# A change to a kernel

A Trainium2 kernel in Tile. Each change is traced through the code before it is run; then its result is given, and at the end why.

## The inputs

From the reference program:

~~~python
D_MODEL = 1024
BATCH = 1
SEQ = 512
DEPTH = 2
CHUNK = 64
Q_BLOCK = 128
D_MIX = D_MODEL
N_GROUPS = 4
GROUP_WIDTH = D_MIX // N_GROUPS
HEAD_DIM = 64
GROUP_HEADS = GROUP_WIDTH // HEAD_DIM
MLA_Q_LORA = D_MODEL // 4
MLA_KV_LORA = D_MODEL // 8
MLA_NOPE = HEAD_DIM
MLA_ROPE = HEAD_DIM // 2
MLA_V = HEAD_DIM
ROPE_BASE = 10000.0
DIFF_QK = HEAD_DIM // 2
IDX_HEADS = 8
IDX_DIM = 32
TOPK_MAX = 256
CONV_WIDTH = 3
NUM_BUCKETS = 32
MAX_DISTANCE = 128
N_BIAS_HEADS = 2 * GROUP_HEADS + GROUP_HEADS
NORM_EPS = 1e-6
NEG = -1e30
IN_COLS = sum(w for _, w in IN_SPLITS)
DEPTH_2 = 1
MIX_WIDTH = D_MODEL
N_HEADS = MIX_WIDTH // HEAD_DIM
N_HEADS_B = N_HEADS // 4
N_HEADS_A = N_HEADS - N_HEADS_B
WIDTH_A = N_HEADS_A * HEAD_DIM
WIDTH_B = N_HEADS_B * HEAD_DIM
DILATED_PATTERNS = ((128, 1), (512, 4), (2048, 16))
DIL_BLOCK = 128
MOBA_BLOCK = 256
MOBA_TOPK = 3
MOBA_QCHUNK = 64
N_MEM = 256
CROSS_HEADS = 4
CROSS_HEAD_DIM = D_MODEL // CROSS_HEADS
REL_BUCKETS = 32
def setup_inputs(seed=0):
    out = dict(first_inputs(seed))
    for name, value in second_inputs(seed + 1).items():
        if name != "x":
            out[name + "_2"] = value
    return out
def setup_inputs(seed=0):
    import zlib
    import numpy as np
    out = dict(_drawn_inputs(seed))
    spreads = {}
    factors = {'mla_qa_g': 8.0,
     'mla_kva_g': 7.48,
     'g_out_b_2': 3.321,
     'g_cross_2': 8.0,
     'g_mem_2': 8.0,
     'g_ffn2_2': 3.751}
    for name, (base, spread) in spreads.items():
        noise = np.random.default_rng([zlib.crc32(name.encode()), seed]).standard_normal(out[name].shape)
        drawn = base * np.exp(spread * noise) if base else spread * noise
        out[name] = __import__('jax').numpy.asarray(drawn.astype(out[name].dtype))
    for name, factor in factors.items():
        out[name] = (out[name] * factor).astype(out[name].dtype)
    return out
~~~

## The kernel

This version passes the check below. Parts that the changes do not touch are left out, as marked.

~~~python
import math
from contextlib import ExitStack
import numpy as np
import concourse.bass as bass
import concourse.tile as tile
from concourse import mybir
F32 = mybir.dt.float32
F32R = mybir.dt.float32r
I32 = mybir.dt.int32
AF = mybir.ActivationFunctionType
OP = mybir.AluOpType
AX = mybir.AxisListType
PSUM = bass.MemoryType.PSUM
DRAM = bass.MemoryType.DRAM
P = 128
S = 512
D = 1024
KT = 8
DEPTH = 2
DFF = 2816
FT = DFF // P
NMEM = 256
EPS = 1e-6
NEG = -1e30
WCH = 1024
UPITCH = 640
UCOPY = 37
_GC = {}
# ... lines 29 to 34 left out
NG = _n
YORDER = (2, 3, 0, 1, 6, 7, 4, 5)
class Net:
    def __init__(self, tc, es, A, out):
        self.tc, self.nc, self.A, self.out = tc, tc.nc, A, out
        nc = self.nc
        pool = lambda **k: es.enter_context(tc.tile_pool(**k))
# ... lines 42 to 47 left out
        self.pj = pool(name="pj", bufs=3, space=PSUM)
        self.sc = pool(name="sc", bufs=2, space=PSUM)
        self.pt = pool(name="pt", bufs=2, space=PSUM)
        self.pv = pool(name="pv", bufs=1, space=PSUM)
        self.dr = pool(name="dr", bufs=1, space=DRAM)
        self.nw, self.wmod = 0, 0
        self.banks = []
        self.ident = self.cst.tile([P, P], F32, name="ident")
        self.gain = self.cst.tile([P, NG], F32, name="gain")
        self.ones = self.cst.tile([P, 2], F32, name="ones")
# ... lines 58 to 60 left out
    def g(self, name, i=0):
        c = _GC[name][0] + i
        return self.gain[:, c:c + 1]
    def urgent(self, offset=2500):
        return self.tc.high_priority(offset=offset)
    def wload(self, src, pool=None, tag="w"):
        nc = self.nc
        n = src.shape[1]
        with self.urgent(6000):
            raw = self.wr.tile([P, WCH], F32, name="raw", tag="raw")
            w = WCH if pool is None else n
            h = (pool or self.wp).tile([P, w], F32R, name="wh", tag=tag + "h")
            l = (pool or self.wp).tile([P, w], F32R, name="wl", tag=tag + "l")
            nc.sync.dma_start(raw[:, :n], src)
            nc.scalar.activation(h[:, :n], raw[:, :n], AF.Copy)
            self.nw += 1
            eng = nc.vector if self.wmod and self.nw % self.wmod == 0 else nc.gpsimd
            eng.tensor_tensor(l[:, :n], raw[:, :n], h[:, :n], op=OP.subtract)
        return h, l
    def mm3(self, ps, a, b, start, stop):
        nc = self.nc
        nc.tensor.matmul(ps, a[0], b[0], start=start, stop=False)
        nc.tensor.matmul(ps, a[0], b[1], start=False, stop=False)
        nc.tensor.matmul(ps, a[1], b[0], start=False, stop=stop)
    def pbank(self):
        p = self.banks.pop(0) if self.banks else "pj"
        return getattr(self, p).tile([P, S], F32, name=p, tag=p)
    def proj(self, src, xs, n=S):
        ps = self.pbank()
        kts = len(xs)
        w = None
        for k in range(kts):
            if k % 8 == 0:
                w = self.wload(src[:, k * P:min(kts, k + 8) * P])
            c = slice((k % 8) * P, (k % 8 + 1) * P)
            self.mm3(ps[:, :n], (w[0][:, c], w[1][:, c]), (xs[k][0][:, :n], xs[k][1][:, :n]), k == 0, k == kts - 1)
        return ps
    def proj_tok(self, srcs, xs, width, evac, toks=4):
        ws = [self.wload(s) for s in srcs]
        kc = srcs[0].shape[1] // width
        for t in range(toks):
            ps = self.pbank()
            tt = slice(t * P, (t + 1) * P)
            for k in range(len(xs)):
                w = ws[k // kc]
                c = slice((k % kc) * width, (k % kc + 1) * width)
                self.mm3(ps[:, :width], (xs[k][0][:, tt], xs[k][1][:, tt]), (w[0][:, c], w[1][:, c]),
                         k == 0, k == len(xs) - 1)
            evac(t, ps)
    def rstd(self, w, n):
        nc = self.nc
        y = self.sm.tile([P, 16], F32, name="rsy", tag="rsy")
        t = self.sm.tile([P, 16], F32, name="rst", tag="rst")
        yy, tt = y[:, :n], t[:, :n]
        nc.vector.tensor_scalar(tt.bitcast(I32), w.bitcast(I32), 1, None, op0=OP.arith_shift_right)
        nc.vector.tensor_scalar(yy.bitcast(I32), tt.bitcast(I32), -1.0, float(0x5F3759DF - 0x400000 - 2 ** 31),
                                op0=OP.mult, op1=OP.add)
        for _ in range(3):
            nc.vector.tensor_tensor(tt, yy, yy, op=OP.mult)
# ... lines 120 to 122 left out
    def sums(self, ps, c0, tiles, toks=4):
        for t in range(toks):
            for i, q in enumerate(tiles):
                self.nc.tensor.matmul(ps[:, c0 + t:c0 + t + 1], q[:, t * P:(t + 1) * P], self.ones[:, 0:1],
                                      start=i == 0, stop=i == len(tiles) - 1)
    def meaneps(self, ps, n, dim):
        v = self.sm.tile([P, 16], F32, name="rsv", tag="rsv")
        self.nc.vector.tensor_scalar(v[:, :n], ps, 0.5 / dim, 0.5 * EPS, op0=OP.mult, op1=OP.add)
        return v
    def bank(self, pj=False):
        if pj:
            return self.pj.tile([P, S], F32, name="pj", tag="pj")
        return self.pv.tile([P, S], F32, name="pv", tag="pv")
    def bcast(self, r, c0, toks=4, pj=False):
        ps = self.bank(pj)
        for t in range(toks):
            self.nc.tensor.transpose(ps[:, t * P:(t + 1) * P], r[:, c0 + t:c0 + t + 1].to_broadcast([P, P]), self.ident)
        return ps
    def rows(self, r, c0=0, toks=4, pool=None):
        ps = self.bcast(r, c0, toks)
        R = (pool or self.ev).tile([P, S], F32, name="R", tag="R", bufs=1)
        self.nc.scalar.activation(R[:, :toks * P], ps[:, :toks * P], AF.Copy)
        return R
    def square(self, acc, src, first, dve, scale=None, n=S):
        nc = self.nc
        kw = {} if scale is None else dict(scale=scale)
        if first:
            nc.scalar.activation(acc[:, :n], src, AF.Square, **kw)
        else:
            q = self.ev.tile([P, S], F32, name="sq", tag="sq", bufs=1)
            nc.scalar.activation(q[:, :n], src, AF.Square, **kw)
            eng = nc.vector if dve else nc.gpsimd
            eng.tensor_tensor(acc[:, :n], acc[:, :n], q[:, :n], op=OP.add)
    def acc(self, name="acc"):
        return self.ev.tile([P, S], F32, name=name, tag=name, bufs=1)
    def norm(self, acc, dim=D, toks=4, pj=False):
        ps = self.bank(pj)
        self.sums(ps, 0, acc if isinstance(acc, list) else [acc], toks)
        v = self.meaneps(ps[:, :toks], toks, dim)
        return self.rstd(v[:, :toks], toks)
    def xsplit(self, src, gcol, n=S, eng=None, cst=None):
        nc = self.nc
        h = self.xhl.tile([P, S], F32R, name="xh", tag="xh")
        l = self.xhl.tile([P, S], F32R, name="xl", tag="xl")
        sc = gcol if cst is None else cst
        nc.scalar.activation(h[:, :n], src, AF.Copy, scale=sc)
        nc.vector.scalar_tensor_tensor(l[:, :n], src, sc, h[:, :n], op0=OP.mult, op1=OP.subtract)
        return h, l
    def hl(self, h, l, src, sub=None):
        nc = self.nc
        nc.scalar.activation(h, src, AF.Copy)
        (sub or nc.gpsimd).tensor_tensor(l, src, h, op=OP.subtract)
    def evt(self, tag="ev", bufs=3, pool=None):
        return (pool or self.ev).tile([P, S], F32, name=tag, tag=tag, bufs=bufs)
    def evac_hl(self, ps, R, h, l, scale=None):
        nc = self.nc
        t = self.evt()
        n = h.shape[1]
        if scale is None:
            nc.vector.tensor_tensor(t[:, :n], ps[:, :n], R[:, :n], op=OP.mult)
        else:
            nc.vector.scalar_tensor_tensor(t[:, :n], ps[:, :n], scale, R[:, :n], op0=OP.mult, op1=OP.mult)
        self.hl(h, l, t[:, :n])
    def xload(self, src, pool=None):
        t = self.evt() if pool is None else self.evt("xo", 2, pool)
        self.nc.sync.dma_start(t, src)
        return t
    def attn_pools(self, es, qk, v, npt):
        tc = self.tc
        pool = lambda **k: es.enter_context(tc.tile_pool(reuse_waits="tile", **k))
        self.ap = pool(name="ap", bufs=1)
        self.qkp = pool(name="qkp", bufs=qk)
        self.vp = pool(name="vp", bufs=v)
        self.st = pool(name="st", bufs=4)
        self.tp = pool(name="tp", bufs=3)
        self.pts = []
        for half, n in enumerate(npt):
            ts = []
            for i in range(n):
                hl = [self.ap.tile([P, 2 + 2 * half, 256], F32R, name=f"pt{c}{half}{i}") for c in "hl"]
                for t in hl:
                    self.nc.vector.memset(t[:, 1 + 2 * half, 0:P].bitcast(F32), 0.0)
                ts.append(hl)
            self.pts.append(ts)
        self.npt = 0
    def next_pt(self):
        self.npt += 1
        return [ts[self.npt % len(ts)] for ts in self.pts]
    def strip(self, dram, h, mask):
        nc = self.nc
        t = self.tp.tile([P, S], F32, name="strip", tag="strip")
        a = dram[:]
        nc.sync.dma_start(t, bass.AP(tensor=a.tensor, offset=a.offset + h * UCOPY * UPITCH + 127,
                                     ap=[[UPITCH - 32, 4], [UPITCH - 1, 32], [1, S]]))
        if mask:
            nc.gpsimd.memset(t[0:64, 448:512], NEG)
        return t
    def logits(self, q, k, r0, nr, qt):
        kn = P * (qt + 1)
        n = max(256, kn)
        ps = self.sc.tile([P, S], F32, name="sc", tag="sc")
        rr = slice(r0, r0 + nr)
        qq = slice(qt * P, (qt + 1) * P)
        self.mm3(ps[:, :n], (q[0][rr, qq], q[1][rr, qq]), (k[0][rr, :n], k[1][rr, :n]), True, True)
        return ps, kn
    def softmax(self, ps, kn, bias):
        nc = self.nc
        st = self.st.tile([P, S], F32, name="st", tag="st")
        nm = self.sm.tile([P, 2], F32, name="nm", tag="nm", bufs=8)
        nc.vector.tensor_tensor_reduce(st[:, :kn], ps[:, :kn], bias, -1.0, 3e38, OP.add, OP.min, nm[:, 0:1])
        nc.scalar.activation(st[:, :kn], st[:, :kn], AF.Exp, bias=nm[:, 0:1], scale=-1.0, accum_out=nm[:, 1:2])
        return st, nm
    def recip(self, nm):
        r = self.sm.tile([P, 1], F32, name="rl", tag="rl", bufs=8)
        self.nc.vector.reciprocal(r, nm[:, 1:2])
        return r
    def transp(self, st, qt, pt):
        nc = self.nc
        ps = self.pt.tile([P, S], F32, name="pt", tag="pt")
        kn = P * (qt + 1)
        for k in range(qt + 1):
            nc.tensor.transpose(ps[:, k * P:(k + 1) * P], st[:, k * P:(k + 1) * P], self.ident)
        v = ps[:, :kn].rearrange("p (a b) -> p a b", b=P)
        h, l = (t[:, 0:qt + 1, P * (qt % 2):P * (qt % 2 + 1)] for t in pt[qt // 2])
        nc.scalar.activation(h, v, AF.Copy)
        nc.vector.tensor_tensor(l, v, h, op=OP.subtract)
    def pvmul(self, pt, V, h):
        nc = self.nc
        ps = self.pv.tile([P, S], F32, name="pv", tag="pv")
        for half in range(2):
            n = 2 + 2 * half
            for k in range(n):
                w = V[:, k, h].rearrange("p a d -> p (a d)")
                for i in range(2):
                    nc.tensor.matmul(ps[:, 256 * half:256 * half + 256], w, pt[half][i][:, k],
                                     start=k == 0 and i == 0, stop=k == n - 1 and i == 1)
        return ps
    def pvout(self, ps, o, half, gate=False):
        nc = self.nc
        rr = slice(64 * half, 64 * half + 64)
        t = self.evt("po", 2, self.ap)
        nc.scalar.activation(t[rr], ps[64:P], AF.Copy)
        if gate:
            nc.vector.tensor_tensor(t[rr], ps[0:64], t[rr], op=OP.add)
            nc.gpsimd.tensor_tensor(o[rr], o[rr], t[rr], op=OP.mult)
        else:
            nc.vector.tensor_tensor(o[rr], ps[0:64], t[rr], op=OP.add)
    def head(self, q, k, r0, nr, bias, V, h, o, half, gate=False):
        nc = self.nc
        pt = self.next_pt()
        for qt in range(4):
            ps, kn = self.logits(q, k, r0, nr, qt)
            st, nm = self.softmax(ps, kn, bias(qt))
            r = self.recip(nm)
            nc.vector.tensor_scalar(st[:, :kn], st[:, :kn], r, None, op0=OP.mult)
            self.transp(st, qt, pt)
        ps = self.pvmul(pt, V, h)
        self.pvout(ps, o, half, gate)
    def vsplit(self, V, t, ps, heads, rcol=None, width=64):
        nc = self.nc
        v = ps[:, :heads * 64].rearrange("p (a d) -> p a d", a=heads)
        with self.urgent():
            if rcol is None:
                nc.scalar.activation(V[:, t, :, 0, :], v, AF.Copy)
                nc.vector.tensor_tensor(V[:, t, :, 1, :], v, V[:, t, :, 0, :], op=OP.subtract)
            else:
                nc.scalar.activation(V[:, t, :, 0, :], v, AF.Copy, scale=rcol)
                nc.vector.scalar_tensor_tensor(V[:, t, :, 1, :], v, rcol, V[:, t, :, 0, :], op0=OP.mult, op1=OP.subtract)
    def vtile(self):
        return self.vp.tile([P, 4, 4, 2, 64], F32R, name="V", tag="V")
    def qkt(self, name="qk"):
        t = self.qkp.tile([P, 2, S], F32R, name=name, tag="qk")
        return t[:, 0, :], t[:, 1, :]
    def qkproj(self, src, xs, R, scale=None):
        ps = self.proj(src, xs)
        h, l = self.qkt()
        with self.urgent():
            self.evac_hl(ps, R, h, l, scale)
        return h, l
    def bias_table(self, rel, oneh, add, heads, name):
        nc = self.nc
        rb = self.sm.tile([32, 16], F32, name="rb", tag="rb", bufs=1)
        nc.sync.dma_start(rb[:, :heads], rel)
        d0 = self.dr.tile([heads, UPITCH], F32, name=name + "u")
        for c0, c1 in ((0, 512), (512, UPITCH)):
# ... lines 308 to 310 left out
            ps = self.bank()
            nc.tensor.matmul(ps[:heads, :n], rb[:, :heads], oh[0:32, :n], start=True, stop=True)
            u = self.evt()
            if add is None:
                nc.vector.tensor_copy(u[:heads, :n], ps[:heads, :n])
            else:
                nc.sync.dma_start(u[:heads, :n], add[:, c0:c1])
                nc.vector.tensor_tensor(u[:heads, :n], ps[:heads, :n], u[:heads, :n], op=OP.add)
            nc.sync.dma_start(d0[:, c0:c1], u[:heads, :n])
        d1 = self.dr.tile([heads, UCOPY, UPITCH], F32, name=name)
# ... lines 321 to 323 left out
    def gate(self, src, xs, R, G):
        nc = self.nc
        ps = self.proj(src, xs)
        with self.urgent():
            nc.vector.tensor_tensor(G, ps, R, op=OP.mult)
            th = self.evt("gv", 2)
            nc.scalar.activation(th, G, AF.Tanh, scale=0.5)
            nc.vector.scalar_tensor_tensor(G, th, 1.0, G, op0=OP.add, op1=OP.mult)
    def layer(self, l, xs, acc, xold, nxt):
        with ExitStack() as es:
            return self._layer(es, l, xs, acc, xold, nxt)
    def _layer(self, es, l, xs, acc, xold, nxt):
        nc, A, tc = self.nc, self.A, self.tc
        self.attn_pools(es, 10, 2, (2, 1))
        self.gp = es.enter_context(tc.tile_pool(name="gp", bufs=8, reuse_waits="tile"))
        ap, evt = self.ap, self.evt
        W = A["w_in"][l]
        lam0 = 0.8 - 0.6 * math.exp(-0.3 * l)
        self.banks = ["pj", "pj", "pj", "sc", "sc", "pt", "pt"]
        r = self.norm(acc)
        R = self.rows(r)
        zmask = ap.tile([P, S], F32, name="zmask")
        nc.gpsimd.memset(zmask, 0.0)
        nc.gpsimd.memset(zmask[0:64, 448:512], NEG)
        rope = ap.tile([P, S], F32, name="rope")
        nc.sync.dma_start(rope, A["rope"])
        tabc = lambda t: (lambda qt: t[:, 384 - P * qt:512])
        gtile = lambda: self.gp.tile([P, S], F32, name="G", tag="G")
        qkpair = lambda t: (t[:, 0], t[:, 1])
        if l == 0:
            self.tab1 = self.bias_table(A["rel1"], A["oneh1"], None, 12, "tab1")
        Vb = self.vtile()
        self.proj_tok([A["w_bv"][l, i] for i in range(2)], xs, 256,
                      lambda t, ps: self.vsplit(Vb, t, ps, 4, r[:, t:t + 1]))
        qb, kb = [], []
        for j in range(2):
            qb.append(self.qkproj(W[3 + 2 * j], xs, R, 32 ** -0.5))
            kb.append(self.qkproj(W[4 + 2 * j], xs, R))
        lp = ap.tile([P, 4, 32], F32, name="lp")
        nc.sync.dma_start(lp, A["lam"][l:l + 1].to_broadcast([P, 4, 32]))
        lt = ap.tile([P, 2, 32], F32, name="lt")
        nc.vector.tensor_tensor(lt, lp[:, 0::2], lp[:, 1::2], op=OP.mult)
        ls = ap.tile([P, 4], F32, name="ls")
        nc.vector.tensor_reduce(ls[:, 0:2], lt, axis=AX.X, op=OP.add)
        nc.scalar.activation(ls[:, 0:2], ls[:, 0:2], AF.Exp)
        nc.vector.tensor_tensor(ls[:, 2:3], ls[:, 1:2], ls[:, 0:1], op=OP.subtract)
        nc.vector.tensor_scalar(ls[:, 2:3], ls[:, 2:3], -lam0, None, op0=OP.add)
        nlam = ls[:, 2:3]
        oB = [self.gp.tile([P, S], F32, name="o", tag="o", bufs=2) for _ in range(2)]
        for h in range(4):
            T = [tabc(self.strip(self.tab1, 2 * h + m, True)) for m in range(2)]
            pt = self.next_pt()
            for qt in range(4):
                e = []
                for m in range(2):
                    ps, kn = self.logits(qb[h // 2], kb[h // 2], 32 * (2 * (h % 2) + m), 32, qt)
                    e.append(self.softmax(ps, kn, T[m](qt)))
                r0, r1 = self.recip(e[0][1]), self.recip(e[1][1])
                nc.vector.tensor_tensor(r1, r1, nlam, op=OP.mult)
                s0, s1 = e[0][0][:, :kn], e[1][0][:, :kn]
                nc.gpsimd.tensor_scalar(s0, s0, r0, 1.0, op0=OP.mult, op1=OP.mult)
                nc.vector.scalar_tensor_tensor(s0, s1, r1, s0, op0=OP.mult, op1=OP.add)
                self.transp(e[0][0], qt, pt)
            self.pvout(self.pvmul(pt, Vb, h), oB[h // 2], h % 2)
        qi = [self.qkproj(W[m], xs, R) for m in range(2)]
        ps = self.proj(W[2], xs)
        ki = self.qkp.tile([P, 2, S], F32R, name="ki", tag="qk")
        kr = gtile()
        wi = ap.tile([P, 4, 8], F32, name="wi")
        with self.urgent():
            t = evt()
            nc.vector.tensor_tensor(t, ps, R, op=OP.mult)
            nc.scalar.activation(ki[0:32, 0], t[0:32], AF.Copy)
            nc.vector.tensor_tensor(ki[0:32, 1], t[0:32], ki[0:32, 0], op=OP.subtract)
            for gq in range(1, 4):
                nc.gpsimd.dma_start(ki[32 * gq:32 * gq + 32], ki[0:32])
            pw = self.bank(True)
            for q in range(4):
                nc.tensor.transpose(pw[:, 8 * q:8 * q + 8], t[32:40, q * P:(q + 1) * P], self.ident[32:40, 32:40])
            nc.vector.tensor_scalar(wi[:].rearrange("p a b -> p (a b)"), pw[:, 0:32], 1.0 / 16, None, op0=OP.mult)
            u = evt()
            nc.vector.tensor_tensor(kr[64:96], t[64:96], rope[64:96], op=OP.mult)
            nc.vector.tensor_tensor(u[64:96], t[96:P], rope[96:P], op=OP.mult)
            nc.vector.tensor_tensor(kr[64:96], kr[64:96], u[64:96], op=OP.add)
        sel = [None] + [ap.tile([P, P * (qt + 1)], F32, name=f"sel{qt}") for qt in (1, 2, 3)]
        m8 = ap.tile([P, 8], F32, name="m8")
        kk = qkpair(ki)
        for qt in (1, 2, 3):
            a = sel[qt]
            for h in range(8):
                ps, kn = self.logits(qi[h // 4], kk, 32 * (h % 4), 32, qt)
                s = self.st.tile([P, S], F32, name="st", tag="st")
                nc.scalar.activation(s[:, :kn], ps[:, :kn], AF.Relu)
                nc.vector.scalar_tensor_tensor(a, s[:, :kn], wi[:, qt, h:h + 1],
                                               zmask[:, 384 - P * qt:512] if h == 0 else a, op0=OP.mult, op1=OP.add)
        cq = [gtile() for j in range(3)]
        sq = [evt() for j in range(3)]
        for j in range(3):
            ps = self.proj(W[7 + j], xs)
            with self.urgent():
                nc.vector.tensor_tensor(cq[j], ps, R, op=OP.mult)
                nc.scalar.activation(sq[j], cq[j], AF.Square)
        with self.urgent(1000):
            ps = self.bank(True)
            self.sums(ps, 0, sq[0:2])
            self.sums(ps, 4, sq[2:3])
            v = self.sm.tile([P, 16], F32, name="rsv", tag="rsv")
            nc.vector.tensor_scalar(v[:, 0:4], ps[:, 0:4], 0.5 / 256, 0.5 * EPS, op0=OP.mult, op1=OP.add)
            nc.vector.tensor_scalar(v[:, 4:8], ps[:, 4:8], 0.5 / 128, 0.5 * EPS, op0=OP.mult, op1=OP.add)
            rl = self.rstd(v[:, :8], 8)
        G = [None] * 8
        def gates(ms):
            for m in ms:
                G[m] = gtile()
                self.gate(W[14 + m], xs, R, G[m])
        gates((2, 3))
        cn = []
        for j in range(3):
            if j != 1:
                Rl = self.bcast(rl, 4 * (j // 2), pj=True)
            gcol = self.g(f"qa{l}", j) if j < 2 else self.g(f"kva{l}")
            nc.vector.scalar_tensor_tensor(cq[j], cq[j], gcol, Rl, op0=OP.mult, op1=OP.mult)
            h, lo = self.qkt()
            self.hl(h, lo, cq[j])
            cn.append((h, lo))
        gates((0, 1))
        ps = self.pv.tile([P, S], F32, name="pv", tag="pv")
        for j in range(2):
            q = evt("po", 2, self.ap)
            nc.scalar.activation(q, oB[j], AF.Square)
            for t in range(4):
                nc.tensor.matmul(ps[:, 8 * j + 2 * t:8 * j + 2 * t + 2], q[:, t * P:(t + 1) * P], self.half2, start=True, stop=True)
        v = self.meaneps(ps[:, 0:16], 16, 64)
        rs = self.rstd(v[:, :16], 16)
        for j in range(2):
            ex = evt("po", 2, self.ap)
            nc.vector.tensor_copy(ex[:].rearrange("p (a d) -> p a d", d=64),
                                  rs[:, 8 * j:8 * j + 8].unsqueeze(2).to_broadcast([P, 8, 64]))
            ps = self.pv.tile([P, S], F32, name="pv", tag="pv")
            for t in range(4):
                nc.tensor.transpose(ps[:, t * P:(t + 1) * P], ex[:, t * P:(t + 1) * P], self.ident)
            nc.vector.scalar_tensor_tensor(oB[j], oB[j], self.g(f"sub{l}"), ps, op0=OP.mult, op1=OP.mult)
            nc.gpsimd.tensor_tensor(G[2 + j], G[2 + j], oB[j], op=OP.mult)
        wkv = self.wload(A["w_ukv"][l])
        kA = [self.qkp.tile([P, 2, S], F32R, name="kA", tag="qk") for i in range(4)]
        for i in range(4):
            nc.scalar.activation(kA[i][64:96, 0], kr[64:96], AF.Copy)
            nc.gpsimd.tensor_tensor(kA[i][64:96, 1], kr[64:96], kA[i][64:96, 0], op=OP.subtract)
        for i in range(2):
            psk = self.pj.tile([P, S], F32, name="pj", tag="pj")
            c = slice(i * P, (i + 1) * P)
            self.mm3(psk, (wkv[0][:, c], wkv[1][:, c]), cn[2], True, True)
            with self.urgent():
                for j in range(2):
# ... lines 478 to 481 left out
        for t in range(4):
            ps = self.pj.tile([P, S], F32, name="pj", tag="pj")
            tt = slice(t * P, (t + 1) * P)
            self.mm3(ps[:, :256], (cn[2][0][:, tt], cn[2][1][:, tt]), (wkv[0][:, 256:512], wkv[1][:, 256:512]), True, True)
            self.vsplit(Va, t, ps, 4)
        wq = self.wload(A["w_uq"][l])
        qA = []
        for h in range(4):
            ps = self.pj.tile([P, S], F32, name="pj", tag="pj")
            for k in range(2):
                c = slice((k * 4 + h) * P, (k * 4 + h + 1) * P)
                self.mm3(ps, (wq[0][:, c], wq[1][:, c]), cn[k], k == 0, k == 1)
            qh = self.qkt()
            with self.urgent():
                t, u = evt(), evt()
                nc.vector.scalar_tensor_tensor(t[0:96], ps[0:96], 96 ** -0.5, rope[0:96], op0=OP.mult, op1=OP.mult)
                nc.vector.scalar_tensor_tensor(u[64:96], ps[96:P], 96 ** -0.5, rope[96:P], op0=OP.mult, op1=OP.mult)
                nc.vector.tensor_tensor(t[64:96], t[64:96], u[64:96], op=OP.add)
                self.hl(qh[0][0:96], qh[1][0:96], t[0:96])
            qA.append(qh)
        for h in range(4):
            self.head(qA[h], qkpair(kA[h]), 0, 96, tabc(zmask), Va, h, G[h // 2], h % 2, True)
        for qt in (1, 2, 3):
            a = sel[qt]
# ... lines 506 to 513 left out
        for j in range(2):
            qc.append(self.qkproj(W[10 + 2 * j], xs, R, 0.125))
            kc.append(self.qkproj(W[11 + 2 * j], xs, R))
        gates((4, 5))
        for h in range(4):
            T = self.strip(self.tab1, 8 + h, True)
            def bias(qt):
                s = T[:, 384 - P * qt:512]
                if qt == 0:
                    return s
                b = self.st.tile([P, S], F32, name="bs", tag="bs", bufs=1)
                nc.gpsimd.tensor_tensor(b[:, :P * (qt + 1)], s, sel[qt], op=OP.add)
                return b[:, :P * (qt + 1)]
            self.head(qc[h // 2], kc[h // 2], 64 * (h % 2), 64, bias, Vc, h, G[4 + h // 2], h % 2, True)
        for j in range(2):
            y = gtile()
# ... lines 530 to 533 left out
            u = ap.tile([P, S + 2], F32, name="cu", tag="cu", bufs=1)
            with self.urgent():
                nc.vector.tensor_tensor(y, psh, y, op=OP.mult)
                nc.gpsimd.memset(u[:, 0:2], 0.0)
                nc.gpsimd.tensor_tensor(u[:, 2:], y, R, op=OP.mult)
            nc.gpsimd.tensor_scalar(y, u[:, 0:S], self.g(f"conv{l}", j), 1.0, op0=OP.mult, op1=OP.mult)
            for w in (1, 2):
                nc.vector.scalar_tensor_tensor(y, u[:, w:w + S], self.g(f"conv{l}", 2 * w + j), y, op0=OP.mult, op1=OP.add)
            nc.gpsimd.tensor_tensor(y, y, R, op=OP.mult)
            psb = self.proj(W[22 + 4 * j], xs)
            with self.urgent():
                nc.vector.tensor_tensor(y, psb, y, op=OP.mult)
            gd = evt()
            self.gate(W[23 + 4 * j], xs, R, gd)
            nc.gpsimd.tensor_tensor(y, y, gd, op=OP.mult)
            G[6 + j] = y
        ys = [self.xsplit(G[m], None, cst=0.5 * (1.0 - lam0) if m in (2, 3) else 0.5) for m in YORDER[:6]]
        self.wout(A["w_out"][l], A["w_outb"][l], ys,
                  lambda: [self.xsplit(G[m], None, cst=0.5) for m in YORDER[6:]], xold, nxt, gtile)
    def wout(self, w, wb, ys, rest, xold, nxt, tile):
        nc = self.nc
        xn = []
        for m in range(4):
            xo = self.xload(xold[m])
            xn.append(tile())
            ps = self.proj(w[m, :, 0:6 * P], ys)
            with self.urgent():
                nc.vector.tensor_tensor(xn[m], xo, ps, op=OP.add)
        ys = ys + rest()
        wb = self.wload(wb)
        for m in range(4, 8):
            xo = self.xload(xold[m])
            xn.append(tile())
            ps = self.proj(w[m], ys)
            with self.urgent():
                nc.vector.tensor_tensor(xn[m], xo, ps, op=OP.add)
                nxt(m, xn[m])
            m -= 4
            ps = self.pbank()
            for k in range(2):
                c = slice((m * 2 + k) * P, (m * 2 + k + 1) * P)
                self.mm3(ps, (wb[0][:, c], wb[1][:, c]), ys[6 + k], k == 0, k == 1)
            with self.urgent():
                nc.vector.tensor_tensor(xn[m], xn[m], ps, op=OP.add)
                nxt(m, xn[m])
    def ffn(self, wgu, wdown, xs, R, xold, nxt, renorm=None, last=None, mid=None):
        nc, tc = self.nc, self.tc
        self.wmod = 3
        with ExitStack() as es:
            hp = es.enter_context(tc.tile_pool(name="hid", bufs=1, reuse_waits="tile"))
            hs = []
            self.banks = ["pj", "pj", "pj", "sc", "sc", "pt", "pt"] * 8
            for j in range(FT):
                psg = self.proj(wgu[j, 0], xs)
                with self.urgent():
# ... lines 589 to 591 left out
                    nc.scalar.activation(th, p, AF.Tanh, scale=0.5)
                    nc.vector.scalar_tensor_tensor(p, th, 1.0, p, op0=OP.add, op1=OP.mult)
                psu = self.proj(wgu[j, 1], xs)
                h = hp.tile([P, S], F32R, name=f"hh{j}")
                l = hp.tile([P, S], F32R, name=f"hl{j}")
                with self.urgent():
                    nc.vector.tensor_tensor(p, psu, p, op=OP.mult)
                    self.hl(h, l, p)
                hs.append((h, l))
            if mid is not None:
                mid()
            for m in range(8):
# ... lines 604 to 606 left out
                if last is not None and m == KT - 1:
                    break
                ps = self.proj(wdown[m], hs)
                with self.urgent():
                    t = self.evt()
                    nc.vector.scalar_tensor_tensor(t, ps, 0.25, R, op0=OP.mult, op1=OP.mult)
                    xn = self.evt("xn", 2, hp)
                    nc.vector.tensor_tensor(xn, t, xo, op=OP.add)
                    nxt(m, xn)
            if last is not None:
                ws = [self.wload(wdown[m][:, k * P:min(FT, k + 8) * P]) for k in range(0, FT, 8)]
                outs = []
                for i in range(2):
                    c = slice(i * S // 2, (i + 1) * S // 2)
                    ps = self.pbank()
                    for k in range(FT):
                        w, b = ws[k // 8], slice((k % 8) * P, (k % 8 + 1) * P)
                        self.mm3(ps[:, c], (w[0][:, b], w[1][:, b]), (hs[k][0][:, c], hs[k][1][:, c]), k == 0, k == FT - 1)
                    with self.urgent():
                        t = self.evt()
                        nc.vector.scalar_tensor_tensor(t[:, c], ps[:, c], 0.25, R[:, c], op0=OP.mult, op1=OP.mult)
                        nc.vector.tensor_tensor(t[:, c], t[:, c], xo[:, c], op=OP.add)
                        nxt(m, t, c)
                        outs.append(last(c))
                for f in outs:
                    f()
            self.banks = []
    def memstats(self, mp):
        nc, A = self.nc, self.A
        macc = mp.tile([P, NMEM], F32, name="macc")
        ms = []
        for k in range(4):
            t = self.evt()
            nc.sync.dma_start(t, A["mem"][k])
            h = mp.tile([P, S], F32R, name=f"mh{k}")
            l = mp.tile([P, S], F32R, name=f"ml{k}")
            for i in range(2):
                c = slice(i * NMEM, (i + 1) * NMEM)
                gcol = self.g("mem", 2 * k + i)
                self.square(macc, t[:, c], k + i == 0, True, n=NMEM)
                nc.scalar.activation(h[:, c], t[:, c], AF.Copy, scale=gcol)
                nc.vector.scalar_tensor_tensor(l[:, c], t[:, c], gcol, h[:, c], op0=OP.mult, op1=OP.subtract)
                ms.append((h[:, c], l[:, c]))
        rm = self.norm(macc, toks=2)
        rk = self.cst.tile([P, 2], F32, name="rk")
        nc.vector.tensor_copy(rk, rm[:, 0:2])
        ps = self.bcast(rk, 0, 2)
        nc.scalar.activation(macc, ps[:, :NMEM], AF.Copy)
        return ms, rk, macc
    def memory(self, ms, rm, Rm):
        nc, A = self.nc, self.A
        for n in range(2):
            pss = [self.pj.tile([P, S], F32, name="pj", tag="pj") for t in range(2)]
            for k in range(KT):
                if k % 2 == 0:
                    w = self.wload(A["w_cvv"][n, k // 2])
                c = slice((k % 2) * S, (k % 2 + 1) * S)
                for t in range(2):
                    tt = slice(t * P, (t + 1) * P)
                    self.mm3(pss[t], (ms[k][0][:, tt], ms[k][1][:, tt]), (w[0][:, c], w[1][:, c]), k == 0, k == KT - 1)
            for t in range(2):
                with self.urgent():
# ... lines 669 to 673 left out
    def mix(self, xs, acc, xold, nxt):
        with ExitStack() as es:
            return self._mix(es, xs, acc, xold, nxt)
    def _mix(self, es, xs, acc, xold, nxt):
# ... lines 678 to 680 left out
        op = es.enter_context(self.tc.tile_pool(name="op", bufs=8, reuse_waits="tile"))
        otile = lambda: op.tile([P, S], F32, name="o", tag="o")
        mp = es.enter_context(self.tc.tile_pool(name="msp", bufs=1, reuse_waits="tile"))
        self.banks = ["pj", "pj", "pj", "sc", "sc", "pt", "pt"]
        r = self.norm(acc)
        R = self.rows(r)
        o = []
        for g in range(4):
            V = self.vtile()
# ... lines 690 to 692 left out
            for j in range(2):
                qs.append(self.qkproj(A["w_qk2"][4 * g + 2 * j], xs, R, 0.125))
                ks.append(self.qkproj(A["w_qk2"][4 * g + 2 * j + 1], xs, R))
            if g == 0:
                mem = self.memstats(mp)
            if g in (0, 3):
                sacc = self.acc()
            for j in range(2):
                oo = otile()
                o.append(oo)
                for i in range(2):
                    T = self.strip(self.tab2, 4 * g + 2 * j + i, False)
# ... lines 705 to 719 left out
    def cross(self, xs, acc, xold, nxt):
        nc, A, tc = self.nc, self.A, self.tc
        with ExitStack() as es:
            pool = lambda **k: es.enter_context(tc.tile_pool(reuse_waits="tile", **k))
# ... lines 724 to 727 left out
            R = self.rows(r)
            ys = []
            for h in range(4):
                kT = ap.tile([P, 2, 2, NMEM], F32R, name="ckt", tag="ckt", bufs=2)
                vv = ap.tile([P, 2, 2, NMEM], F32R, name="cvt", tag="cvt", bufs=2)
# ... lines 733 to 736 left out
                for j in range(2):
                    ps = self.proj(A["w_cq"][2 * h + j], xs)
                    t = ap.tile([P, 2, S], F32R, name="cqt", tag="cqt", bufs=4)
                    with self.urgent():
                        self.evac_hl(ps, R, t[:, 0], t[:, 1], 1.0 / 16)
                    q.append((t[:, 0], t[:, 1]))
                pth = ap.tile([P, 2, S], F32R, name="cpth", tag="cpth", bufs=2)
                ptl = ap.tile([P, 2, S], F32R, name="cptl", tag="cptl", bufs=2)
                for qt in range(4):
                    ps = self.sc.tile([P, S], F32, name="sc", tag="sc")
                    qq = slice(qt * P, (qt + 1) * P)
                    for k in range(2):
                        self.mm3(ps[:, :NMEM], (q[k][0][:, qq], q[k][1][:, qq]), (kT[:, 0, k], kT[:, 1, k]), k == 0, k == 1)
                    nm = self.sm.tile([P, 2], F32, name="nm", tag="nm", bufs=8)
                    st = stp.tile([P, NMEM], F32, name="cst", tag="cst")
                    nc.vector.tensor_reduce(nm[:, 0:1], ps[:, :NMEM], axis=AX.X, op=OP.max, negate=True)
                    nc.scalar.activation(st, ps[:, :NMEM], AF.Exp, bias=nm[:, 0:1], scale=1.0, accum_out=nm[:, 1:2])
                    rl = self.recip(nm)
                    nc.gpsimd.tensor_scalar(st, st, rl, 1.0, op0=OP.mult, op1=OP.mult)
                    pt = self.pt.tile([P, S], F32, name="pt", tag="pt")
                    for k in range(2):
                        nc.tensor.transpose(pt[:, k * P:(k + 1) * P], st[:, k * P:(k + 1) * P], self.ident)
                    v = pt[:, :NMEM].rearrange("p (a b) -> p a b", b=P)
                    nc.scalar.activation(pth[:, :, qq], v, AF.Copy)
                    nc.vector.tensor_tensor(ptl[:, :, qq], v, pth[:, :, qq], op=OP.subtract)
                for j in range(2):
                    c = slice(j * P, (j + 1) * P)
                    ps = self.pv.tile([P, S], F32, name="pv", tag="pv")
                    for k in range(2):
                        self.mm3(ps, (vv[:, 0, k, c], vv[:, 1, k, c]), (pth[:, k], ptl[:, k]), k == 0, k == 1)
                    yh = ap.tile([P, S], F32R, name=f"yh{2 * h + j}")
                    yl = ap.tile([P, S], F32R, name=f"yl{2 * h + j}")
                    nc.scalar.activation(yh, ps, AF.Copy)
                    nc.vector.tensor_tensor(yl, ps, yh, op=OP.subtract)
                    ys.append((yh, yl))
            for m in range(8):
                xo = self.xload(xold[m], ap)
                ps = self.proj(A["w_co"][m], ys)
                with self.urgent():
                    xn = self.evt("xn", 2, ap)
                    nc.vector.tensor_tensor(xn, ps, xo, op=OP.add)
                    nxt(m, xn)
    def run(self, stop=None):
        nc, A = self.nc, self.A
        self.half2 = self.cst.tile([P, 2], F32, name="half2")
# ... lines 782 to 784 left out
        gf1 = self.cst.tile([P, 8], F32, name="gf1")
        cf, c1 = _GC["final"][0], _GC["ffn1"][0]
        nc.vector.tensor_tensor(gf1, self.gain[:, cf:cf + 8], self.gain[:, c1:c1 + 8], op=OP.mult)
        X = [A["x"]] + [self.out if stop == i else self.dr.tile([KT, P, S], F32, name=f"xs{i}") for i in range(1, 6)]
        def prep(gname, store, two=False):
# ... lines 790 to 792 left out
            def f(m, x):
                n = box["n"] = box.get("n", 0) + 1
                gcol = gname(m) if callable(gname) else self.g(gname, m)
                box["xs"][m] = self.xsplit(x, gcol)
                self.square(box["acc"], x, n == 1, n == KT)
                if two:
                    self.square(box["acc2"], x, n == 1, n == KT, scale=self.g("final", m))
                if store is not None:
                    nc.sync.dma_start(store[m], x)
            return box, f
        b = {"acc": self.acc(), "xs": []}
        with self.tc.tile_pool(name="xin", bufs=8, reuse_waits="tile") as xi:
            ts = []
            for m in range(KT):
                t = xi.tile([P, S], F32, name="xi")
                nc.sync.dma_start(t, A["x"][m])
                b["xs"].append(self.xsplit(t, self.g("norm0", m)))
                ts.append(t)
            for m in range(KT):
                self.square(b["acc"], ts[m], m == 0, True)
        b1, f = prep("norm1", X[1])
        self.layer(0, b["xs"], b["acc"], X[0], f)
        if stop == 1:
            return
        b2, f = prep(lambda m: gf1[:, m:m + 1], X[2], True)
        self.layer(1, b1["xs"], b1["acc"], X[1], f)
        if stop == 2:
            return
        with self.tc.tile_pool(name="r0p", bufs=1, reuse_waits="tile") as rp:
# ... lines 822 to 825 left out
            nc.vector.tensor_scalar(v[:, 4:8], v[:, 0:4], EPS, None, op0=OP.mult)
            nc.vector.scalar_tensor_tensor(v[:, 4:8], ps[:, 4:8], 0.5 / D, v[:, 4:8], op0=OP.mult, op1=OP.add)
            r = self.rstd(v[:, :8], 8)
            R1 = self.rows(r, 4)
            R0 = self.rows(r, 0, pool=rp)
            def renorm(m, x):
                nc.vector.scalar_tensor_tensor(x, x, self.g("final", m), R0, op0=OP.mult, op1=OP.mult)
            def mid():
                self.tab2 = self.bias_table(A["rel2"], A["oneh2"], A["add2"], 16, "tab2")
# ... lines 835 to 838 left out
        with self.tc.tile_pool(name="kvp", bufs=1, reuse_waits="tile") as kv:
            self.memK = kv.tile([P, 8, NMEM], F32, name="mk")
            self.memV = kv.tile([P, 2, D], F32, name="mv")
# ... lines 842 to 849 left out
        R = self.rows(self.norm(b5["acc"]))
        acc = self.acc()
        with self.tc.tile_pool(name="fin", bufs=1, reuse_waits="tile") as fp:
            xg = fp.tile([P, KT, S], F32, name="xg")
            sq = fp.tile([P, S], F32, name="sqlast")
            def nxt(m, x, c=slice(0, S)):
                if m == KT - 1:
                    nc.scalar.activation(sq[:, c], x[:, c], AF.Square)
                else:
                    self.square(acc, x, m == 0, False)
                nc.scalar.activation(xg[:, m, c], x[:, c], AF.Copy, scale=self.g("final2", m))
            def last(c):
# ... lines 862 to 864 left out
                R = self.evt("gv", 2)
                nc.scalar.activation(R[:, :n], ps[:, :n], AF.Copy)
                def out():
                    for m in range(KT):
                        eng = nc.gpsimd if m % 3 == 2 else nc.vector
                        eng.tensor_tensor(xg[:, m, c], xg[:, m, c], R[:, :n], op=OP.mult)
                        if m % 2:
                            nc.sync.dma_start(self.out[m - 1:m + 1, :, c].rearrange("k p s -> p k s"), xg[:, m - 1:m + 1, c])
                return out
            self.ffn(A["w_gu2"], A["w_d2"], b5["xs"], R, X[5], nxt, last=last)
def program(tc, A, out, stop=None):
    with ExitStack() as es:
        Net(tc, es, A, out).run(stop)
def _bucket1(rel):
    n = np.abs(rel)
    nf = np.maximum(n, 8).astype(np.float32)
    large = 8 + (np.log(nf / np.float32(8)) / np.float32(math.log(16)) * np.float32(8)).astype(np.int32)
    large = np.minimum(large, 15)
    return np.where(rel > 0, 16, 0) + np.where(n < 8, n, large)
def _bucket2(dist):
    n = np.maximum(dist, 0)
    nf = np.maximum(n, 1).astype(np.float32)
    large = 16 + (np.log(nf / np.float32(16)) / np.float32(math.log(128)) * np.float32(16)).astype(np.int32)
    large = np.minimum(large, 31)
    return np.where(n < 16, n, large)
# ... lines 890 to 910 left out
def _fm(w, cols=None):
    if cols is not None:
        w = w[:, cols]
    k, m = w.shape
    return np.ascontiguousarray(w.reshape(k // P, P, m // P, P).transpose(2, 1, 0, 3)).reshape(m // P, P, k)
def _tm(w, chunks):
    k, m = w.shape
    kc = k // P // chunks
    return np.ascontiguousarray(w.reshape(chunks, kc, P, m).transpose(0, 2, 1, 3)).reshape(chunks, P, kc * m)
_OFF = {}
# ... lines 921 to 926 left out
def layout(inp):
    I = {k: np.asarray(v) for k, v in inp.items()}
    A = dict(_constants())
# ... lines 930 to 945 left out
    O = _OFF
# ... lines 947 to 992 left out
def build(arrays, stop=None):
    import concourse.bacc as bacc
    nc = bacc.Bacc("TRN2", target_bir_lowering=False, num_devices=1)
    A = {k: nc.dram_tensor(f"in_{k}_dram", v.shape, mybir.dt.from_np(v.dtype), kind="ExternalInput").ap()
         for k, v in arrays.items()}
    out = nc.dram_tensor("out_0_dram", (KT, P, S), F32, kind="ExternalOutput").ap()
    with tile.TileContext(nc, schedule_with_timeline_sim=True) as tc:
        program(tc, A, out, stop)
    return nc
def kernel(**inputs):
    from concourse.bass_utils import run_bass_kernel_spmd
    arrays = layout(inputs)
    nc = build(arrays)
    r = run_bass_kernel_spmd(nc, [{f"in_{k}_dram": v for k, v in arrays.items()}], core_ids=[0])
    got = r.results[0]["out_0_dram"]
    return np.ascontiguousarray(got.reshape(D, S).T)[None]
~~~

## The check

Each version is built for the chip and then run in the instruction-level simulator with its race detector on. The run must end, and the outputs must be finite and agree with the reference within bounds. A version can fail by a data race, a semaphore race, a deadlock, NaN or inf, wrong values, a read of memory that it has not written, or a refusal by the build. The simulator fills memory that was never written with NaN and refuses most reads of bytes that still belong to an earlier tile. Tile gives a tile its slot at its first write; tiles of one tag take their slots in the order in which the code first writes them, while other ready work may be reordered; a deadlock over slots is found when the kernel is built.

## Change 1, to the kernel above

~~~diff
--- before.py
+++ after.py
@@ -220,10 +220,12 @@
     def logits(self, q, k, r0, nr, qt):
         kn = P * (qt + 1)
         n = max(256, kn)
-        ps = self.sc.tile([P, S], F32, name="sc", tag="sc")
+        if qt != 1:
+            self.scb = self.sc.tile([P, S], F32, name="sc", tag="sc")
+        ps = self.scb[:, 256:512] if qt == 1 else self.scb[:, 0:n]
         rr = slice(r0, r0 + nr)
         qq = slice(qt * P, (qt + 1) * P)
-        self.mm3(ps[:, :n], (q[0][rr, qq], q[1][rr, qq]), (k[0][rr, :n], k[1][rr, :n]), True, True)
+        self.mm3(ps, (q[0][rr, qq], q[1][rr, qq]), (k[0][rr, :n], k[1][rr, :n]), True, True)
         return ps, kn
     def softmax(self, ps, kn, bias):
         nc = self.nc
@@ -373,17 +375,20 @@
         for h in range(4):
             T = [tabc(self.strip(self.tab1, 2 * h + m, True)) for m in range(2)]
             pt = self.next_pt()
-            for qt in range(4):
-                e = []
+            for qts in ((0, 1), (2,), (3,)):
+                e = {}
                 for m in range(2):
-                    ps, kn = self.logits(qb[h // 2], kb[h // 2], 32 * (2 * (h % 2) + m), 32, qt)
-                    e.append(self.softmax(ps, kn, T[m](qt)))
-                r0, r1 = self.recip(e[0][1]), self.recip(e[1][1])
-                nc.vector.tensor_tensor(r1, r1, nlam, op=OP.mult)
-                s0, s1 = e[0][0][:, :kn], e[1][0][:, :kn]
-                nc.gpsimd.tensor_scalar(s0, s0, r0, 1.0, op0=OP.mult, op1=OP.mult)
-                nc.vector.scalar_tensor_tensor(s0, s1, r1, s0, op0=OP.mult, op1=OP.add)
-                self.transp(e[0][0], qt, pt)
+                    for qt in qts:
+                        ps, kn = self.logits(qb[h // 2], kb[h // 2], 32 * (2 * (h % 2) + m), 32, qt)
+                        e[m, qt] = self.softmax(ps, kn, T[m](qt))
+                for qt in qts:
+                    kn = P * (qt + 1)
+                    r0, r1 = self.recip(e[0, qt][1]), self.recip(e[1, qt][1])
+                    nc.vector.tensor_tensor(r1, r1, nlam, op=OP.mult)
+                    s0, s1 = e[0, qt][0][:, :kn], e[1, qt][0][:, :kn]
+                    nc.gpsimd.tensor_scalar(s0, s0, r0, 1.0, op0=OP.mult, op1=OP.mult)
+                    nc.vector.scalar_tensor_tensor(s0, s1, r1, s0, op0=OP.mult, op1=OP.add)
+                    self.transp(e[0, qt][0], qt, pt)
             self.pvout(self.pvmul(pt, Vb, h), oB[h // 2], h % 2)
         qi = [self.qkproj(W[m], xs, R) for m in range(2)]
         ps = self.proj(W[2], xs)
@@ -410,12 +415,21 @@
         kk = qkpair(ki)
         for qt in (1, 2, 3):
             a = sel[qt]
-            for h in range(8):
-                ps, kn = self.logits(qi[h // 4], kk, 32 * (h % 4), 32, qt)
+            kn = P * (qt + 1)
+            nb = 2 if qt == 1 else 1
+            qq = slice(qt * P, (qt + 1) * P)
+            for h0 in range(0, 8, nb):
+                ps = self.sc.tile([P, S], F32, name="sc", tag="sc")
+                for h in range(h0, h0 + nb):
+                    rr = slice(32 * (h % 4), 32 * (h % 4) + 32)
+                    q = qi[h // 4]
+                    self.mm3(ps[:, (h - h0) * kn:(h - h0 + 1) * kn], (q[0][rr, qq], q[1][rr, qq]),
+                             (kk[0][rr, :kn], kk[1][rr, :kn]), True, True)
                 s = self.st.tile([P, S], F32, name="st", tag="st")
-                nc.scalar.activation(s[:, :kn], ps[:, :kn], AF.Relu)
-                nc.vector.scalar_tensor_tensor(a, s[:, :kn], wi[:, qt, h:h + 1],
-                                               zmask[:, 384 - P * qt:512] if h == 0 else a, op0=OP.mult, op1=OP.add)
+                nc.scalar.activation(s[:, :nb * kn], ps[:, :nb * kn], AF.Relu)
+                for h in range(h0, h0 + nb):
+                    nc.vector.scalar_tensor_tensor(a, s[:, (h - h0) * kn:(h - h0 + 1) * kn], wi[:, qt, h:h + 1],
+                                                   zmask[:, 384 - P * qt:512] if h == 0 else a, op0=OP.mult, op1=OP.add)
         cq = [gtile() for j in range(3)]
         sq = [evt() for j in range(3)]
         for j in range(3):
~~~

### Trace

1. The diff, hunk by hunk.
 - `logits`: the pool `sc` (PSUM, 2 slots of one 2 KiB bank) is asked for a tile only when `qt != 1`. The handle is kept in `self.scb`. qt 1 writes columns 256:512 of the bank that qt 0 used, and the others write `0:n`.
 - Difference attention: qt 0 and 1 are handled together, m outside qt. The dict `e` is keyed (m, qt). Tags touched are `sc`, `st`, `nm`, `rl` and `pt`.
 - Indexer: at qt 1, two heads share one `sc` bank at columns 0:256 and 256:512. One Relu covers 512 columns, followed by two accumulations into `sel[1]`. qt 2 and 3 keep one head per bank.

2. Widths in `logits`. qt 0: kn=128, n=256, out `[:, 0:256]`. qt 1: kn=256, n=256, out `[:, 256:512]`. qt 2: n=384. qt 3: n=512. The moving operand has n columns in each case, so shapes agree, and each matmul stays within 512 fp32 of one bank. `softmax` reads `ps[:, :kn]`, which for qt 1 is bank columns 256:512, just written. No unwritten bytes are read.

3. Does the `start=True` of qt 1 harm qt 0? The Trainium skill (PSUM) says that it clears the written bits of the whole bank, not the data. In `head`, the order is `logits(0)`, `softmax(0)`, then `logits(1)`. The softmax depends on all three matmuls of qt 0, so that sum is complete. The qt 1 matmuls write the bank that VectorE reads for qt 0, and Tile orders a same-bank pair on two engines within one tensor. The PE write therefore waits for `tensor_tensor_reduce`. Both the bits and the bank access close here.

4. Can `self.scb` be stale at qt 1? In `head` the loop is 0,1,2,3, so qt 0 sets it just before. In the difference branch the calls are (m0,qt0),(m0,qt1),(m1,qt0),(m1,qt1), so each qt 1 follows its own qt 0. No other `sc` tile is first written in between. The calls in `_mix` are partly left out; whether they go only through `head` is not printed. The tile's release follows its last accessor, the softmax of qt 1.

5. Is `st` large enough for the difference group? The pool has `bufs=4`. Tiles first written: e[0,0], e[0,1], e[1,0], e[1,1], four slots. Their later uses (recip, the scaling, `transp`) ask for no further `st`. The fifth request is for qt 2, whose first write can wait for a release, at the latest that of e[0,0] after its transpose. That transpose needs only a `pt` bank and an earlier `pt` copy. `nm` has 8 slots with 4 in use; `rl` has 8 with 2 per qt. `sc` has two slots: m0's bank is free after its qt 1 softmax, and none of those steps waits on something later. No cycle.

6. Values of the difference branch. `kn = P * (qt + 1)` is recomputed in the second loop, so it is 128 for qt 0 and 256 for qt 1. `s0`, `s1`, `r0` and `r1` take the matching keys. `transp` writes the probability tile of half 0 at columns 0:128 for qt 0 and 128:256 for qt 1, as its own indices say. For qts (2,) and (3,) the loop reduces to the old one. Arithmetic unchanged.

7. Indexer shapes. qt 1: kn=256, nb=2, h0 = 0,2,4,6. Trip h0=0: head 0 to `ps[:, 0:256]`, head 1 to `ps[:, 256:512]`. Relu reads 512 columns, all written. Then `a` accumulates from `s[:, 0:256]` with `wi[:, 1, 0:1]` and zmask (256:512, 256 wide), then from `s[:, 256:512]` with `wi[:, 1, 1:2]`. Last trip h0=6: heads 6 and 7, `qi[1]`. qt 2: kn=384, nb=1. qt 3: kn=512, nb=1. The old code also had n = kn for these qt. Operands and columns are right, and head order in the sum is unchanged.

8. Written bits of the indexer bank. Six matmuls are issued: head 0 (start, none, stop), then head 1 (start, none, stop). Is the second start able to fall inside group 0? Tile gives two TensorE instructions on one bank their queue order, and the skill says matmuls start and complete in program order. Head 0's sum is finished before head 1's first write lands. The accumulation arithmetic closes.

9. Which part of the array does each head use? `rr = slice(32 * (h % 4), 32 * (h % 4) + 32)`. For h0=0: head 0 contracts on partitions 0:32, head 1 on 32:64. With K=32 these are row tiles at row 0 and row 32. For h0=2 they are rows 64 and 96; h0=4 repeats 0 and 32, and h0=6 repeats 64 and 96. M is 128, so both outputs cover all four quadrants of the bank.

10. Is a write from row tile 0 ordered against a write from row tile 32 in the same bank? Between the third matmul of head 0 and the first of head 1 there is no reader; the Relu comes only after all six. There is no semaphore either, because both are on TensorE and get only queue order. The Trainium skill (TensorE, packing small matmuls) states that matmuls of different row tiles run concurrently, starting about 4 ns apart, against some 100 ns of streaming for 256 columns. The PSUM page states that different row tiles may not access one bank at the same time, that software must keep them apart, and that two such writes raise a collision, with disjoint columns no protection by name: the bank is one RAM per partition. Queue order is thus insufficient here. The two writes overlap in a bank with nothing ordering them.

11. Correction to step 8: its order result protects the bits only in terms of issue and completion order. It does not prevent simultaneous access by heads 0 and 1, which is the fault of step 10.

12. Does the same hazard exist in the other new sharing? In `logits`, qt 0 and qt 1 use the same `r0`, hence the same row tile, and the softmax read stands between them with a real wait. Before the change each head of the indexer had its own `sc` tile, and reuse of a slot waited on the Relu of its former owner. Grouping two heads took away exactly that wait between heads 0 and 1.

13. Space and legality. No SBUF tile is added, and `sc` keeps two banks. ScalarE reads 512 fp32 from one PSUM bank; VectorE reads `s` from SBUF. The matmul operands keep their partition ranges equal on both sides (`rr` for q and kk). Nothing to refuse appears.

14. Weighing. Steps 2 to 8 leave values, slots and written bits sound. Step 10 is met in layer 0 at qt 1, on the first pair, and repeats in all four pairs whatever the schedule, since no wait separates the row tiles. The forecast is a PSUM bank conflict between matmuls of different row tiles; the remaining doubt is whether the checker models concurrent row tiles.

Verdict before the run: it fails with a data race (chance of passing: 14 in 100).

### Result

The version failed with a data race.

~~~text
PsumBankConflict: PSUM bank conflict (core 0): PE WRITE(sc_1202) and the earlier PE WRITE(sc_1202) both use PSUM bank 3, partitions 0-31, and nothing orders them: the earlier instruction is PE instruction #458 and engine PE is only synchronized with PE instructions through #440. PSUM collision: two Tensor Engine matmuls from different row tiles (stationary operands at SBUF partitions 0 and 32, tiling mode 32x128) write the same PSUM bank quadrant (partitions 0-127 and 0-127) without ordering. The PE array runs different row tiles of one tiling mode concurrently; on trn2 this is NRT error 1004 (PSUM_COLLISION) at 4 or more fp32 columns per matmul and silently wrong sums at 1-2 columns.
Prior Instruction I-1205 :  PE Matmult out=[dt.float32@sc_1202_set:[[512, 128], [1, 256]]] in=[dt.float32r@ki_1178_set:[[1024, 32], [1, 256]], dt.float32r@qk_1106_set+640:[[1024, 32], [1, 128]]] start_tensor_calc=False stop_tensor_calc=True tile_size=(32, 128) tile_position=(0, 0) 
Current Instruction I-1206 :  PE Matmult wait:S[DMASW0_49]>=16 out=[dt.float32@sc_1202_set+256:[[512, 128], [1, 256]]] in=[dt.float32r@ki_1178_set+32768:[[1024, 32], [1, 256]], dt.float32r@qk_1106_set+32896:[[1024, 32], [1, 128]]] start_tensor_calc=True stop_tensor_calc=False tile_size=(32, 128) tile_position=(32, 0) 
~~~

## Trying a fix

Step 10 found it: I-1205 ends head 0 at SBUF partition 0 and I-1206 starts head 1 at 32, both in `sc_1202`, bank 3, with PE known only through #440 against #458. A repair must pair heads of equal `h % 4`: h and h + 4.

~~~diff
--- before.py
+++ after.py
@@ -419,15 +419,15 @@
             nb = 2 if qt == 1 else 1
             qq = slice(qt * P, (qt + 1) * P)
-            for h0 in range(0, 8, nb):
+            for h0 in range(8 // nb):
                 ps = self.sc.tile([P, S], F32, name="sc", tag="sc")
-                for h in range(h0, h0 + nb):
+                for i, h in enumerate(range(h0, 8, 8 // nb)):
                     rr = slice(32 * (h % 4), 32 * (h % 4) + 32)
                     q = qi[h // 4]
-                    self.mm3(ps[:, (h - h0) * kn:(h - h0 + 1) * kn], (q[0][rr, qq], q[1][rr, qq]),
+                    self.mm3(ps[:, i * kn:(i + 1) * kn], (q[0][rr, qq], q[1][rr, qq]),
                              (kk[0][rr, :kn], kk[1][rr, :kn]), True, True)
                 s = self.st.tile([P, S], F32, name="st", tag="st")
                 nc.scalar.activation(s[:, :nb * kn], ps[:, :nb * kn], AF.Relu)
-                for h in range(h0, h0 + nb):
-                    nc.vector.scalar_tensor_tensor(a, s[:, (h - h0) * kn:(h - h0 + 1) * kn], wi[:, qt, h:h + 1],
+                for i, h in enumerate(range(h0, 8, 8 // nb)):
+                    nc.vector.scalar_tensor_tensor(a, s[:, i * kn:(i + 1) * kn], wi[:, qt, h:h + 1],
                                                    zmask[:, 384 - P * qt:512] if h == 0 else a, op0=OP.mult, op1=OP.add)
         cq = [gtile() for j in range(3)]
~~~

At qt 1 the pairs become (0, 4), (1, 5), (2, 6) and (3, 7), so both groups in a bank use one row tile and queue order suffices. At qt 2 and 3 the range still yields one head. Slots and counts are unchanged. The sum into `sel[1]` takes another order, a rounding change only, and `zmask` still enters first at head 0. Faults after the indexer, hidden so far, are the remaining risk. Chance of passing: 88 in 100.

The patched version passed the check.

The run confirms that pairing heads `h` and `h + 4` passes the check; the patched version was not run on a chip. The patch cures the fault and keeps two heads per bank and the wide Relu; it gives up only the head order of the sum into `sel[1]` at qt 1. The try's word "must" is too strict: a separate bank for each head, as before the change, or a real wait between the two groups would also keep the row tiles apart. No other printed place needs the same mending. The change's hunks passed together, so none is proven alone.

## Why change 1 failed

The rule is in the Trainium skill's PSUM page: different row tiles may not write one bank at the same time, and software has to keep them apart. Before the change each indexer head had its own `sc` tile, so neighbours used different banks and reuse of a slot waited for a Relu. A chip would be harmed: the skill measured error 1004 at 4 or more columns, and here there are 256.

The trace in hindsight. The trace's forecast was right; steps 9 and 10 decided it. Step 8 says falsely that head 0's sum is finished before head 1's first write lands: matmuls complete in order, but those of different row tiles overlap, so that write can land while head 0's third matmul still writes. Step 11 corrects this only in part, because it still lets the order protect the written bits, and step 14 repeats that they are sound. Step 12 says that the grouping took away a wait between heads 0 and 1. With two `sc` slots these heads had different banks and needed no wait; the Relu wait stood between heads that reused one slot, such as 0 and 2. What they lost was the separate bank. The first result settles step 14's doubt: the checker does model concurrent row tiles. Step 4 left the callers in `_mix` open; the patched version keeps the shared `logits` bank and the regrouped difference loop, and the check accepts both.

To carry over. When several small-K matmul groups of one tiling mode are packed into one PSUM bank quadrant, check that their stationary operands start at the same partition, or that a real wait or an explicit drain separates them; disjoint columns and queue order do not protect different row tiles.
